# A change to a kernel

A Trainium2 kernel in Tile for eight cores. Each change is traced through the code before it is run; then its result is given, and at the end why.

## The inputs

From the reference program:

~~~python
D_MODEL = 1024
BATCH = 1
SEQ = 256
DEPTH = 1
D_MIX = D_MODEL
D_SSM = D_MIX // 2
D_ATTN = D_MIX - D_SSM
SSM_GROUP = 16
N_SSM_GROUPS = D_SSM // SSM_GROUP
SSM_STATE = 64
DT_MIN = 1e-3
DT_MAX = 1e-1
HEAD_DIM = 64
N_HEADS = D_ATTN // HEAD_DIM
MOBA_BLOCK = 256
MOBA_TOPK = 3
Q_CHUNK = 16
D_FF = -(-8 * D_MODEL // (3 * 256)) * 256
RMS_EPS = 1e-6
kernel_name = "hybrid_s5_moba_block"
_first_inputs = setup_float32
_narrow_inputs = setup_float32
~~~

The reference program's inputs, by name, type and shape, before any split over the cores:

~~~text
x: bfloat16 [1, 256, 1024]
g_pre_mix: bfloat16 [1, 1024]
w_in: bfloat16 [1, 1024, 2048]
ssm_a_re: bfloat16 [1, 32, 64]
ssm_a_im: bfloat16 [1, 32, 64]
ssm_log_dt: bfloat16 [1, 32]
ssm_b_re: bfloat16 [1, 32, 64, 16]
ssm_b_im: bfloat16 [1, 32, 64, 16]
ssm_c_re: bfloat16 [1, 32, 16, 64]
ssm_c_im: bfloat16 [1, 32, 16, 64]
ssm_d: bfloat16 [1, 32, 16]
w_glu: bfloat16 [1, 512, 512]
b_glu: bfloat16 [1, 512]
g_ssm_out: bfloat16 [1, 512]
g_attn_out: bfloat16 [1, 512]
w_out: bfloat16 [1, 1024, 1024]
g_post_mix: bfloat16 [1, 1024]
g_pre_ffn: bfloat16 [1, 1024]
w_gate: bfloat16 [1, 1024, 2816]
w_up: bfloat16 [1, 1024, 2816]
w_down: bfloat16 [1, 2816, 1024]
g_post_ffn: bfloat16 [1, 1024]
~~~

## The kernel

This version passes the check below. Lines that stand in the diff are not repeated here, as marked.

~~~python
# ... lines 1 to 4 stand in the diff
OP = mybir.AluOpType
AX = mybir.AxisListType
BF = mybir.dt.bfloat16
F32 = mybir.dt.float32
def input_shard_spec():
    a = ("core_a", "core_b", "hbm")
    spec = {n: (None, a, None) for n in ("ssm_a_re", "ssm_a_im", "ssm_d")}
    spec["ssm_log_dt"] = (None, a)
    for n in ("ssm_b_re", "ssm_b_im", "ssm_c_re", "ssm_c_im"):
        spec[n] = (None, a, None, None)
    spec["w_gate"] = (None, None, a)
    spec["w_up"] = (None, None, a)
    spec["w_down"] = (None, a, None)
    return spec
def kernel(tc, ins, outs):
    nc = tc.nc
    out = outs[0]
    V, S, P, T = nc.vector, nc.scalar, nc.gpsimd, nc.tensor
    EPS = 1e-6
    G8 = [list(range(8))]
    with (
        tc.sbuf_pool(name="sb", bufs=1) as sb,
        tc.psum_pool(name="ps", bufs=8) as pp,
    ):
        def psum(name, dt=F32):
            n = 512 if dt == F32 else 1024
            return pp.tile([128, n], dt, name=name, tag="bank")
        def tile(shape, dt, name):
            return sb.tile(shape, dt, name=name)
        YS = tile([128, 4, 32], BF, "YS")
        YA = tile([128, 4, 32], BF, "YA")
# ... lines 36 to 41 stand in the diff
        ar4 = tile([4, 2, 128], BF, "ar4")
        ar = tile([128, 2, 4], F32, "ar")
        ldt = tile([128, 4], BF, "ldt")
        BA = tile([128, 4, 16], BF, "BA")
        BB = tile([128, 4, 16], BF, "BB")
        gpre = tile([128, 8], BF, "gpre")
        cc = tile([64, 2, 128], BF, "cc")
        dsk = tile([64, 1], BF, "dsk")
        wgl = tile([128, 4, 512], BF, "wgl")
        wo = tile([128, 8, 1024], BF, "wo")
        bgl = tile([128, 512], BF, "bgl")
        gsa = tile([128, 2, 4], BF, "gsa")
        xo = tile([128, 256], BF, "xo")
        gpm = tile([128, 256], BF, "gpm")
        gffn = tile([128, 4, 2], BF, "gffn")
        wg = tile([128, 4, 704], BF, "wg")
# ... lines 58 to 110 stand in the diff
        V.memset(epst[:], EPS)
        onesf = tile([128, 128], F32, "onesf")
        V.memset(onesf[:], 1.0)
        onesb = tile([128, 32], BF, "onesb")
        V.memset(onesb[:], 1.0)
        iz = tile([64, 192], BF, "iz")
        V.memset(iz[:], 0.0)
        HX = tile([128, 7, 4, 16], BF, "HX")
        V.memset(HX[:, 4:7], 0.0)
        VZ1 = tile([128, 4, 4, 64], BF, "VZ1")
        V.memset(VZ1[:], 0.0)
        mgn = tile([128, 5, 4], F32, "mgn")
        V.memset(mgn[:, 4, :], 1.0)
# ... lines 124 to 129 stand in the diff
        rbp = psum("rbp")
        qp = psum("qp")
        vp = psum("vp")
        def heat(dst, n):
            for _ in range(n):
                T.matmul(dst[:, 0:512], lhsT=wj[:, 0:128], rhs=wj[:], start=True, stop=True, skip_group_check=True)
        ss = tile([128, 2], F32, "ss")
# ... lines 137 to 222 stand in the diff
        V.tensor_tensor(L[:].rearrange("p a n g -> p a (n g)"), sc5[:],
                        mgn[:].rearrange("p n g -> p (n g)").unsqueeze(1).broadcast_to([128, 2, 20]), OP.mult)
        D = tile([128, 2, 16], F32, "D")
        Lf = L[:].rearrange("p a n g -> p a (n g)")
        V.tensor_tensor(D[:], Lf[:, :, 0:16], Lf[:, :, 4:20], OP.subtract)
        FA = tile([128, 2, 4, 4], F32, "FA")
        FB = tile([128, 2, 4, 4], F32, "FB")
        Dv = D[:].rearrange("p a (n g) -> p (a n) g", g=4)
        V.tensor_tensor(FA[:].rearrange("p a n g -> p (a n) g"), Dv, pa[:, 0].unsqueeze(1).broadcast_to([128, 8, 4]), OP.mult)
        V.tensor_tensor(FB[:].rearrange("p a n g -> p (a n) g"), Dv, pa[:, 1].unsqueeze(1).broadcast_to([128, 8, 4]), OP.mult)
        fr = tile([128, 4, 4], F32, "fr")
        fi = tile([128, 4, 4], F32, "fi")
        V.tensor_tensor(fr[:], FA[:, 0], FB[:, 1], OP.add)
        V.tensor_tensor(fi[:], FA[:, 1], FB[:, 0], OP.subtract)
        def co(c):
# ... lines 238 to 261 stand in the diff
                for l in range(2):
                    tau = 2 * h + l
                    for k in ks:
                        T.matmul(up[64 * l : 64 * l + 64, h * 64 : h * 64 + 64], lhsT=win[:, 4 * k, :],
                                 rhs=xT[:, k, tau * 64 : tau * 64 + 64], start=(k == 0 and h == 0), stop=(k == 7), skip_group_check=True)
            if q == 1:
                for h in range(2):
                    T.matmul(rbp[:, h * 128 : h * 128 + 128], lhsT=onesf[:], rhs=dg[:, h, :], start=True, stop=True)
            for k in ks:
                T.matmul(qp[:, 0:256], lhsT=win[:, 4 * k + 1 : 4 * k + 3, :].rearrange("p f c -> p (f c)"),
                         rhs=xT[:, k, :], start=(k == 0), stop=(k == 7), skip_group_check=True)
            for h in range(2):
# ... lines 274 to 280 stand in the diff
        W = tile([128, 2, 128], BF, "W")
        rb = tile([128, 4, 64], F32, "rb")
        S.copy(rb[:].rearrange("p t c -> p (t c)"), rbp[:, 0:256])
        S.copy(W[:].rearrange("p h m -> p (h m)"), wps[:, 0:256])
        Us = tile([128, 2, 64], BF, "Us")
        for l in range(2):
            sl = slice(64 * l, 64 * l + 64)
            V.tensor_tensor(Us[sl], up[sl, 0:128].rearrange("p (h c) -> p h c", h=2),
# ... lines 289 to 311 stand in the diff
            T.matmul(ep[:, 0:256], lhsT=W[:, h, :], rhs=UEf[h], start=(h == 0), stop=(h == 1), skip_group_check=True)
# ... lines 313 to 318 stand in the diff
                i0 = (3 - tau) + 2 * h
                own = tau // 2 == h
                if i0 + 2 <= 7:
                    T.matmul(o, lhsT=HXf[:, i0 * 64 : i0 * 64 + 128], rhs=CN, start=True, stop=not own, skip_group_check=True)
                if own:
                    l = tau % 2
                    T.matmul(o, lhsT=iz[:, 64 * (1 - l) : 64 * (1 - l) + 128], rhs=dD[:], start=False, stop=True, skip_group_check=True)
        m1 = tile([128, 256], F32, "m1")
        m2 = tile([128, 256], F32, "m2")
        mm = tile([128, 256], F32, "mm")
# ... lines 329 to 360 stand in the diff
            for h in range(2):
                T.matmul(yp[0:64, o : o + 64], lhsT=TT[:, h, tau, :], rhs=Us[:, h, :],
                         start=(tau == 0 and h == 0), stop=False, skip_group_check=True)
        for w_ in (wc, wn):
            for tau in range(4):
                o = tau * 64
# ... lines 367 to 389 stand in the diff
        for q in range(2):
            V.tensor_scalar_mul(pn[:, q, :], pe[:, q, :], rs[:, q : q + 1])
        ptp = psum("ptp", BF)
        for kt in range(2):
            for q in range(2):
                T.transpose(ptp[:, kt * 256 + q * 128 : kt * 256 + q * 128 + 128],
                            pn[:, q, kt * 128 : kt * 128 + 128], ident[:])
        pt = tile([128, 2, 256], BF, "pt")
        V.tensor_copy(pt[:].rearrange("p k q -> p (k q)"), ptp[:, 0:512])
# ... lines 399 to 415 stand in the diff
            mv = msum[:].rearrange("p (j i) -> p j i", j=4)
            P.affine_select(mv, mv, pattern=[[0, 4], [-1, 32]], compare_op=OP.not_equal, fill=1.0,
                            base=-32 * jj, channel_multiplier=1)
        perm = tile([128, 128], F32, "perm")
# ... lines 420 to 438 stand in the diff
            attg = tile([128, 4, 32], BF, "attg")
            V.tensor_tensor(attg[:], att, gsa[:, 1, :].unsqueeze(2).broadcast_to([128, 4, 32]), OP.mult)
            sqa = tile([128, 8, 32], BF, "sqa")
            V.scalar_tensor_tensor(sqa[:, 4:8], att, 4.0, att, OP.mult, OP.mult)
            glp = psum("glp")
            for e in range(4):
                o = glp[:, e * 32 : e * 32 + 32]
                T.matmul(o, lhsT=bgl[:].rearrange("p (m e) -> p e m", e=4)[:, e], rhs=onesb[:], start=True, stop=False)
                for g in range(4):
                    T.matmul(o, lhsT=wgl[:, g, :].rearrange("p (m e) -> p e m", e=4)[:, e], rhs=gel[:, g, :], start=False, stop=(g == 3))
            th_ = tile([128, 4, 32], F32, "th_")
            S.activation(th_[:].rearrange("p e i -> p (e i)"), glp[:, 0:128], AF.Tanh, scale=0.5)
            zg = tile([128, 4, 32], BF, "zg")
            V.scalar_tensor_tensor(zg[:], th_[:], 1.0, gelg[:], OP.add, OP.mult)
            z0 = tile([128, 4, 32], F32, "z0")
            V.scalar_tensor_tensor(z0[:], th_[:], 1.0, gel, OP.add, OP.mult)
            V.tensor_tensor(sqa[:, 0:4], z0[:], z0[:], OP.mult)
            ssp = psum("ssp")
            for y in (1, 0):
                for g in range(4):
                    for j in range(4):
                        T.matmul(ssp[32 * j : 32 * j + 32, y : y + 1], lhsT=sqa[:, 4 * y + g, :],
                                 rhs=onesb[:, 0:1], start=(g == 0), stop=(g == 3),
                                 skip_group_check=True, tile_position=(0, 32 * j))
            rst0 = tile([128, 2], F32, "rst0")
            S.activation(rst0[:], ssp[:, 0:2], AF.Sqrt, scale=1.0 / 2048, bias=epst[:])
            rst = tile([128, 2], F32, "rst")
            V.reciprocal(rst[:], rst0[:])
            oap = psum("oap")
            osp = psum("osp")
            for dst, src, y in ((oap, attg, 1), (osp, zg, 0)):
                for g in range(4):
                    for j in range(4):
                        T.matmul(dst[32 * j : 32 * j + 32, 0:256], lhsT=src[:, g, :],
                                 rhs=wo[:, 4 * y + g, j * 256 : j * 256 + 256], start=(g == 0), stop=(g == 3),
                                 skip_group_check=True, tile_position=(0, 32 * j))
            ya = tile([128, 256], F32, "ya")
            S.mul(ya[:], oap[:, 0:256], rst[:, 1:2])
            y = tile([128, 256], F32, "y")
            V.scalar_tensor_tensor(y[:], osp[:, 0:256], rst[:, 0:1], ya[:], OP.mult, OP.add)
            def rms_rows(srcs, nm, sel):
                col = tile([128, len(srcs)], F32, nm + "c")
                for i, s_ in enumerate(srcs):
                    jk = tile([128, 256], BF, nm + f"j{i}")
                    S.activation(jk[:, 0 : s_.shape[-1]], s_, AF.Square, accum_out=col[:, i : i + 1])
                rp = psum(nm + "p")
                for i in range(len(srcs)):
                    T.matmul(rp[:, 0:1], lhsT=sel[:], rhs=col[:, i : i + 1], start=(i == 0), stop=(i == len(srcs) - 1))
                m_ = tile([128, 1], F32, nm + "m")
                S.activation(m_[:], rp[:, 0:1], AF.Sqrt, scale=1.0 / 1024, bias=epst[:])
                r_ = tile([128, 1], F32, nm + "r")
                V.reciprocal(r_[:], m_[:])
                return r_
            ry = rms_rows([y[:]], "ry", msum)
            yg = tile([128, 256], F32, "yg")
            V.tensor_tensor(yg[:], y[:], gpm[:], OP.mult)
            x2 = tile([128, 256], F32, "x2")
            V.scalar_tensor_tensor(x2[:], yg[:], ry[:], xo[:], OP.mult, OP.add)
            xpp = psum("xpp")
            T.matmul(xpp[:, 0:256], lhsT=perm[:], rhs=x2[:], start=True, stop=True)
            x2p = tile([128, 256], F32, "x2p")
            V.tensor_copy(x2p[:], xpp[:, 0:256])
            rx = rms_rows([x2[:]], "rx", msum)
            h2 = tile([128, 128, 2], BF, "h2")
            V.tensor_scalar_mul(h2[:].rearrange("p c t -> p (c t)"), x2[:], rx[:])
            H = [tile([128, 128], BF, f"H{t}") for t in range(2)]
            for t in range(2):
                hp = psum(f"hp{t}", BF)
                T.transpose(hp[:, 0:128], h2[:, :, t], ident[:])
                V.tensor_tensor(
                    H[t][:].rearrange("p (j i) -> p j i", j=4), hp[:, 0:128].rearrange("p (j i) -> p j i", j=4),
                    gffn[:, :, t].unsqueeze(2).broadcast_to([128, 4, 32]), OP.mult)
                send(1 + t, HA[t][:], H[t][:], repeat="R p f -> S p R f")
            fw = [(0, 128, 2), (1, 128, 2), (256, 96, 1)]
            gup = [psum(f"gup{f}") for f in range(3)]
            for t in range(2):
                for f, (f0, fn, fst) in enumerate(fw):
                    for u, wt in enumerate((wg, wup)):
                        for j in range(4):
                            T.matmul(gup[f][0:fn, u * 256 : u * 256 + 256],
                                     lhsT=wt[:, j, t * 352 + f0 : t * 352 + f0 + (fn - 1) * fst + 1 : fst],
                                     rhs=HA[t][:, :, 32 * j : 32 * j + 32],
                                     start=(t == 0 and j == 0 and u == 0), stop=(t == 1 and j == 3),
                                     skip_group_check=True)
            fT = [tile([128, 256], BF, f"fT{f}") for f in range(3)]
            for f, (f0, fn, fst) in enumerate(fw):
                sg = tile([128, 256], F32, f"sg{f}")
                S.activation(sg[0:fn], gup[f][0:fn, 0:256], AF.Silu)
                V.tensor_tensor(fT[f][0:fn], sg[0:fn], gup[f][0:fn, 256:512], OP.mult)
            fo = psum("fo")
            for t in range(2):
                pt_ = tile([128, 8, 32, 4], BF, f"pw{t}")
                for j in range(4):
                    dp = psum(f"dp{t}{j}")
                    m = 2 * j + t
                    for f, (f0, fn, fst) in enumerate(fw):
                        T.matmul(dp[:, 0:256], lhsT=wd[0:fn, f, m * 128 : m * 128 + 128],
                                 rhs=fT[f][0:fn], start=(f == 0), stop=(f == 2))
                    dv = dp[:, 0:256].rearrange("p (s i) -> p s i", s=8)
                    if j % 2:
                        S.copy(pt_[:, :, :, j], dv)
                    else:
                        V.tensor_copy(pt_[:, :, :, j], dv)
                send(3 + t, PR[t][:], pt_[:].rearrange("p s i j -> p s (i j)"), rearrange="R p S f -> S p R f")
            for t in range(2):
                for r in range(8):
                    T.matmul(fo[:, t * 128 : t * 128 + 128], lhsT=PR[t][:, r, :], rhs=ident[:],
                             start=(r == 0), stop=(r == 7))
            rf = rms_rows([fo[:, 0:128], fo[:, 128:256]], "rf", msum2)
            fg = tile([128, 256], F32, "fg")
            V.tensor_tensor(fg[:], fo[:, 0:256], gpf[:], OP.mult)
            o_ = tile([128, 256], BF, "o_")
            V.scalar_tensor_tensor(o_[:], fg[:], rf[:], x2p[:], OP.mult, OP.add)
            send(5, OG[:], o_[:], repeat="R p f -> S p R f")
            nc.sync.dma_start(out=out[0].rearrange("(r i) (j c) -> (i j) r c", r=8, j=4), in_=OG[:])
~~~

## The check

Each version is built for the chip and then run in the instruction-level simulator with its race detector on. The run must end, and the outputs must be finite and agree with the reference within bounds. A version can fail by a data race, a semaphore race, a deadlock, NaN or inf, wrong values, a read of memory that it has not written, or a refusal by the build. The simulator fills memory that was never written with NaN and refuses most reads of bytes that still belong to an earlier tile. Tile gives a tile its slot at its first write; tiles of one tag take their slots in the order in which the code first writes them, while other ready work may be reordered; a deadlock over slots is found when the kernel is built.

## Change 1, to the kernel above

~~~diff
--- before.py
+++ after.py
@@ -1,4 +1,5 @@
 import math
+from contextlib import ExitStack
 import concourse.bass as bass
 from concourse import mybir
 AF = mybir.ActivationFunctionType
@@ -36,6 +37,17 @@
         HA = [tile([128, 8, 128], BF, f"HA{t}") for t in range(2)]
         PR = [tile([128, 8, 128], BF, f"PR{t}") for t in range(2)]
         OG = tile([128, 8, 256], BF, "OG")
+        stack = ExitStack()
+        ccx = stack.enter_context(tc.collective(
+            replica_groups=G8, sems=7,
+            shared_outs=[YS[:], YA[:], HA[0][:], HA[1][:], PR[0][:], PR[1][:], OG[:]]))
+        sems = ccx.sems
+        def send(i, dst, src, **kw):
+            inc = ccx.remote_dma_broadcast_einops(dst, src, remote_sem=sems[i], **kw)
+            ccx.wait_inc(sems[i], inc, acquire=[dst])
+        E = mybir.EngineType
+        order = ExitStack()
+        order.enter_context(tc.manual_schedule(engines={E.PE, E.DVE, E.Activation, E.SP, E.Pool}))
         x = ins["x"][0]
         xs = tile([128, 2, 1024], BF, "xs")
         win = tile([128, 32, 64], BF, "win")
@@ -58,53 +70,70 @@
         wup = tile([128, 4, 704], BF, "wup")
         wd = tile([128, 3, 1024], BF, "wd")
         gpf = tile([128, 256], BF, "gpf")
+        scl = tile([128, 4], F32, "scl")
+        V.memset(scl[:, 1:2], math.pi / 2)
+        V.memset(scl[0:64, 0:1], 6.2831850)
+        V.memset(scl[64:128, 0:1], -6.2831850)
+        V.memset(scl[0:64, 2:3], 1.0)
+        V.memset(scl[64:128, 2:3], -1.0)
+        nsg, hpi = scl[:, 2:3], scl[:, 1:2]
+        warm = tile([128, 1], F32, "warm")
+        S.activation(warm[:], hpi, AF.Sin)
         xv = x.rearrange("(c h l) d -> h l c d", h=2, l=2)
         nc.sync.dma_start(out=xs[:, 0, :], in_=xv[0])
+        S.dma_start(out=xs[:, 1, :], in_=xv[1])
         S.dma_start(out=ldt[:], in_=ins["ssm_log_dt"][0].partition_broadcast(128))
-        S.dma_start(out=xs[:, 1, :], in_=xv[1])
         for q, n in enumerate(("ssm_a_re", "ssm_a_im")):
             S.dma_start(out=ar4[:, q, :].rearrange("g (r p) -> g r p", r=2),
                         in_=ins[n][0].unsqueeze(1).broadcast_to([4, 2, 64]))
-        S.dma_start(out=cc[:, 0, 0:64], in_=ins["ssm_c_re"][0].rearrange("g h p -> (g h) p"))
-        S.dma_start(out=cc[:, 0, 64:128], in_=ins["ssm_c_im"][0].rearrange("g h p -> (g h) p"))
         pid = nc.sync.partition_id()
         wi = ins["w_in"][0].rearrange("(p k) (f c) -> p (k f) c", k=8, f=4)
-        for q in range(2):
+        def wload(q):
             nc.sync.dma_start(out=win[:, 16 * q : 16 * q + 16, :],
                               in_=wi[:, 16 * q : 16 * q + 16, bass.ds(pid * 64, 64)])
-        nc.sync.dma_start(out=dsk[:], in_=ins["ssm_d"][0].rearrange("g (h o) -> (g h) o", o=1))
+        wload(0)
+        nc.sync.dma_start(out=cc[:, 0, 0:64], in_=ins["ssm_c_re"][0].rearrange("g h p -> (g h) p"))
+        nc.sync.dma_start(out=cc[:, 0, 64:128], in_=ins["ssm_c_im"][0].rearrange("g h p -> (g h) p"))
+        wload(1)
         nc.sync.dma_start(out=wgl[:], in_=ins["w_glu"][0].rearrange("(p g) e -> p g e", g=4))
+        wov = ins["w_out"][0].rearrange("(y p g) e -> y p g e", y=2, g=4)
+        nc.sync.dma_start(out=wo[:, 0:4, :], in_=wov[0])
         nc.sync.dma_start(out=gsa[:, 0, :], in_=ins["g_ssm_out"][0].rearrange("(p g) -> p g", g=4))
         nc.sync.dma_start(out=gsa[:, 1, :], in_=ins["g_attn_out"][0].rearrange("(p g) -> p g", g=4))
-        wov = ins["w_out"][0].rearrange("(y p g) e -> y p g e", y=2, g=4)
-        for y in (1, 0):
-            nc.sync.dma_start(out=wo[:, 4 * y : 4 * y + 4, :], in_=wov[y])
         V.memset(bgl[:], 0.0)
         nc.sync.dma_start(out=bgl[0:1, :], in_=ins["b_glu"][:, :])
+        nc.sync.dma_start(out=wo[:, 4:8, :], in_=wov[1])
+        nc.sync.dma_start(out=xo[:], in_=x[bass.ds(pid * 32, 32), :].rearrange("i (j c) -> j i c", j=4))
+        nc.sync.dma_start(out=gpm[:], in_=ins["g_post_mix"][0].rearrange("(j c) -> j c", j=4).unsqueeze(1).broadcast_to([4, 32, 256]))
+        nc.sync.dma_start(out=gffn[:], in_=ins["g_pre_ffn"][0].rearrange("(j c t) -> c j t", j=4, t=2))
+        nc.sync.dma_start(out=gpf[:], in_=ins["g_post_ffn"][0].rearrange("(j c) -> j c", j=4).unsqueeze(0).broadcast_to([32, 4, 256]))
         ident = tile([128, 128], BF, "ident")
         P.memset(ident[:], 0.0)
         P.affine_select(ident[:], ident[:], pattern=[[-1, 128]], compare_op=OP.not_equal,
                         fill=1.0, base=0, channel_multiplier=1)
         P.dma_start(out=gpre[:], in_=ins["g_pre_mix"][0].rearrange("(p k) -> p k", k=8))
-        P.dma_start(out=BA[0:64], in_=ins["ssm_b_re"][0].rearrange("g p h -> p g h"))
-        P.dma_start(out=BA[64:128], in_=ins["ssm_b_im"][0].rearrange("g p h -> p g h"))
+        P.dma_start(out=dsk[:], in_=ins["ssm_d"][0].rearrange("g (h o) -> (g h) o", o=1))
         kk = tile([128, 64], F32, "kk")
         P.iota(kk[:], pattern=[[4, 64]], base=0, channel_multiplier=0, allow_small_or_imprecise_dtypes=True)
         nn = tile([128, 5], F32, "nn")
         P.iota(nn[:], pattern=[[-1, 5]], base=4, channel_multiplier=0, allow_small_or_imprecise_dtypes=True)
+        kix = tile([128, 256], F32, "kix")
+        P.iota(kix[:], pattern=[[1, 4], [4, 64]], base=0, channel_multiplier=0, allow_small_or_imprecise_dtypes=True)
+        qix = tile([128, 2], F32, "qix")
+        for l in range(2):
+            P.iota(qix[64 * l : 64 * l + 64], pattern=[[2, 2]], base=l, channel_multiplier=4, allow_small_or_imprecise_dtypes=True)
+        mg = tile([128, 4], F32, "mg")
+        P.memset(mg[:], 1.0)
+        for l in range(2):
+            sl = slice(64 * l, 64 * l + 64)
+            P.affine_select(mg[sl], mg[sl], pattern=[[-16, 4]], compare_op=OP.is_ge, fill=0.0,
+                            base=0, channel_multiplier=1)
+            P.affine_select(mg[sl], mg[sl], pattern=[[16, 4]], compare_op=OP.is_ge, fill=0.0,
+                            base=15, channel_multiplier=-1)
+        wj = tile([128, 512], BF, "wj")
+        V.memset(wj[:], 0.0)
         ebase = tile([128, 4], F32, "ebase")
         V.memset(ebase[:], math.e)
-        wj = tile([128, 512], BF, "wj")
-        V.memset(wj[:], 0.0)
-        scl = tile([128, 4], F32, "scl")
-        V.memset(scl[0:64, 0:1], 6.2831850)
-        V.memset(scl[64:128, 0:1], -6.2831850)
-        V.memset(scl[:, 1:2], math.pi / 2)
-        V.memset(scl[0:64, 2:3], 1.0)
-        V.memset(scl[64:128, 2:3], -1.0)
-        nsg, hpi = scl[:, 2:3], scl[:, 1:2]
-        warm = tile([128, 1], F32, "warm")
-        S.activation(warm[:], scl[:, 1:2], AF.Sin)
         mhalf = tile([128, 2], F32, "mhalf")
         V.memset(mhalf[:], -0.5)
         epst = tile([128, 1], F32, "epst")
@@ -124,6 +153,11 @@
         identf = tile([128, 128], F32, "identf")
         V.tensor_copy(identf[:], ident[:])
         V.tensor_copy(iz[:, 64:128], ident[0:64, 0:64])
+        V.tensor_scalar_mul(kk[:], kk[:], 1.0 / (2 * math.pi))
+        V.tensor_scalar_mul(nn[:], nn[:], 1.0 / (2 * math.pi))
+        cmask = tile([128, 2, 256], BF, "cmask")
+        for q in range(2):
+            V.tensor_scalar(cmask[:, q, :], kix[:], qix[:, q : q + 1], -1.0e30, OP.is_gt, OP.mult)
         up = psum("up")
         xp = [psum(f"xp{q}", BF) for q in range(2)]
         cps = psum("cps", BF)
@@ -137,86 +171,85 @@
         junk = tile([128, 1024], BF, "junk")
         junk2 = tile([128, 1024], BF, "junk2")
         xT = tile([128, 8, 256], BF, "xT")
-        heat(up, 8)
-        for h in range(2):
-            S.activation((junk, junk2)[h][:], xs[:, h, :], AF.Square, accum_out=ss[:, h : h + 1])
+        def xtr(h):
             for k in range(8):
-                T.transpose(xp[k // 4][:, (k % 4) * 256 + h * 128 : (k % 4) * 256 + h * 128 + 128],
+                T.transpose(xp[h][:, k * 128 : k * 128 + 128],
                             xs[:, h, :].rearrange("s (c k) -> s k c", k=8)[:, k], ident[:])
+        heat(up, 6)
+        xtr(0)
+        for q in range(2):
+            T.transpose(cps[:, 128 + 4 * q : 132 + 4 * q], ar4[:, q, :], ident[0:4, 0:4])
+        xtr(1)
+        S.activation(junk[:], xs[:, 0, :], AF.Square, accum_out=ss[:, 0:1])
+        S.dma_start(out=BA[0:64], in_=ins["ssm_b_re"][0].rearrange("g p h -> p g h"))
+        S.dma_start(out=BA[64:128], in_=ins["ssm_b_im"][0].rearrange("g p h -> p g h"))
+        S.activation(junk2[:], xs[:, 1, :], AF.Square, accum_out=ss[:, 1:2])
         dt = tile([128, 4], F32, "dt")
         P.tensor_tensor(dt[:], ebase[:], ldt[:], OP.pow)
+        def xev(h):
+            V.tensor_tensor(
+                xT[:, 0:4, h * 128 : h * 128 + 128],
+                xp[h][:, 0:512].rearrange("p (k s) -> p k s", k=4),
+                gpre[:, 0:4].unsqueeze(2).broadcast_to([128, 4, 128]), OP.mult)
+        gprf = tile([128, 4], F32, "gprf")
+        V.tensor_copy(gprf[:], gpre[:, 4:8])
+        dD = tile([64, 64], BF, "dD")
+        V.tensor_scalar_mul(dD[:], ident[0:64, 0:64], dsk[:])
+        V.tensor_copy(ar[:].rearrange("p q g -> p (q g)"), cps[:, 128:136])
+        xev(0)
         sq = tile([128, 2, 4], F32, "sq")
         den = tile([128, 4], F32, "den")
         pa = tile([128, 2, 4], F32, "pa")
-        V.tensor_scalar_mul(nn[:], nn[:], 1.0 / (2 * math.pi))
-        V.tensor_scalar_mul(kk[:], kk[:], 1.0 / (2 * math.pi))
-        for q in range(2):
-            T.transpose(cps[:, 128 + 4 * q : 132 + 4 * q], ar4[:, q, :], ident[0:4, 0:4])
-        V.tensor_copy(ar[:].rearrange("p q g -> p (q g)"), cps[:, 128:136])
-        V.tensor_tensor(sq[:], ar[:], ar[:], OP.mult)
-        V.tensor_tensor(den[:], sq[:, 0], sq[:, 1], OP.add)
-        V.reciprocal(den[:], den[:])
-        V.tensor_tensor(pa[:], ar[:], den[:].unsqueeze(1).broadcast_to([128, 2, 4]), OP.mult)
-        gprf = tile([128, 4], F32, "gprf")
-        V.tensor_copy(gprf[:], gpre[:, 4:8])
-        def xev(h):
-            V.tensor_tensor(
-                xT[:, 0:4, h * 128 : h * 128 + 128],
-                xp[0][:].rearrange("p (k s) -> p k s", k=4)[:, :, h * 128 : h * 128 + 128],
-                gpre[:, 0:4].unsqueeze(2).broadcast_to([128, 4, 128]), OP.mult)
-        xev(0)
         tr = tile([128, 2, 4], F32, "tr")
-        V.tensor_tensor(tr[:], ar[:], dt[:].unsqueeze(1).broadcast_to([128, 2, 4]), OP.mult)
-        P.tensor_tensor(mgn[:, 3, :], ebase[:], tr[:, 0], OP.pow)
         a5 = tile([128, 20], F32, "a5")
         r5 = tile([128, 20], F32, "r5")
         f5 = tile([128, 20], F32, "f5")
         b5 = tile([128, 20], F32, "b5")
         MAGIC = 12582912.0
+        V.tensor_tensor(tr[:], ar[:], dt[:].unsqueeze(1).broadcast_to([128, 2, 4]), OP.mult)
+        P.tensor_tensor(mgn[:, 3, :], ebase[:], tr[:, 0], OP.pow)
+        V.tensor_tensor(sq[:], ar[:], ar[:], OP.mult)
         V.tensor_tensor(a5[:].rearrange("p (n g) -> p n g", g=4), tr[:, 1].unsqueeze(1).broadcast_to([128, 5, 4]),
                         nn[:].unsqueeze(2).broadcast_to([128, 5, 4]), OP.mult)
+        V.tensor_tensor(den[:], sq[:, 0], sq[:, 1], OP.add)
         V.tensor_scalar(r5[:], a5[:], MAGIC, MAGIC, OP.add, OP.subtract)
+        V.reciprocal(den[:], den[:])
         V.tensor_tensor(f5[:], a5[:], r5[:], OP.subtract)
+        V.tensor_tensor(pa[:], ar[:], den[:].unsqueeze(1).broadcast_to([128, 2, 4]), OP.mult)
         V.scalar_tensor_tensor(b5[:], f5[:], -1.0, f5[:], OP.mult, OP.max)
-        sc5 = tile([128, 2, 20], F32, "sc5")
-        S.activation(sc5[:, 1, :], f5[:], AF.Sin, scale=6.2831850)
-        S.activation(sc5[:, 0, :], b5[:], AF.Sin, scale=-6.2831850, bias=hpi)
-        xev(1)
-        for k in range(4, 8):
-            S.mul(xT[:, k, :], xp[1][:, (k - 4) * 256 : (k - 4) * 256 + 256], gprf[:, k - 4 : k - 3])
         ms = tile([128, 2], F32, "ms")
         V.tensor_scalar(ms[:], ss[:], 1.0 / 1024, EPS, OP.mult, OP.add)
         r1 = tile([128, 2], F32, "r1")
         P.tensor_tensor(r1[:], ms[:], mhalf[:], OP.pow)
+        sc5 = tile([128, 2, 20], F32, "sc5")
+        def xeva(h, k):
+            S.mul(xT[:, k, h * 128 : h * 128 + 128], xp[h][:, k * 128 : k * 128 + 128], gprf[:, k - 4 : k - 3])
+        xeva(0, 4)
+        xeva(0, 5)
+        S.activation(sc5[:, 1, :], f5[:], AF.Sin, scale=6.2831850)
+        S.activation(sc5[:, 0, :], b5[:], AF.Sin, scale=-6.2831850, bias=hpi)
+        xeva(0, 6)
+        xeva(0, 7)
+        xev(1)
+        for k in range(4, 8):
+            xeva(1, k)
+        V.tensor_copy(cc[:, 1, 0:64], cc[:, 0, 64:128])
+        V.tensor_copy(cc[:, 1, 64:128], cc[:, 0, 0:64])
+        V.tensor_scalar_mul(BB[0:64], BA[64:128], -1.0)
+        V.tensor_copy(BB[64:128], BA[0:64])
+        for q in range(2):
+            T.transpose(cps[:, q * 64 : q * 64 + 64], cc[:, q, :], ident[0:64, 0:64])
         aK = tile([128, 256], F32, "aK")
         rK = tile([128, 256], F32, "rK")
         P.tensor_tensor(
             aK[:].rearrange("p (g k) -> p g k", g=4),
             tr[:, 1].unsqueeze(2).broadcast_to([128, 4, 64]),
             kk[:].unsqueeze(1).broadcast_to([128, 4, 64]), OP.mult)
-        mg = tile([128, 4], F32, "mg")
-        P.memset(mg[:], 1.0)
-        for l in range(2):
-            sl = slice(64 * l, 64 * l + 64)
-            P.affine_select(mg[sl], mg[sl], pattern=[[-16, 4]], compare_op=OP.is_ge, fill=0.0,
-                            base=0, channel_multiplier=1)
-            P.affine_select(mg[sl], mg[sl], pattern=[[16, 4]], compare_op=OP.is_ge, fill=0.0,
-                            base=15, channel_multiplier=-1)
-        kix = tile([128, 256], F32, "kix")
-        P.iota(kix[:], pattern=[[1, 4], [4, 64]], base=0, channel_multiplier=0, allow_small_or_imprecise_dtypes=True)
-        qix = tile([128, 2], F32, "qix")
-        for l in range(2):
-            P.iota(qix[64 * l : 64 * l + 64], pattern=[[2, 2]], base=l, channel_multiplier=4, allow_small_or_imprecise_dtypes=True)
-        V.tensor_copy(cc[:, 1, 0:64], cc[:, 0, 64:128])
-        V.tensor_copy(cc[:, 1, 64:128], cc[:, 0, 0:64])
-        for q in range(2):
-            T.transpose(cps[:, q * 64 : q * 64 + 64], cc[:, q, :], ident[0:64, 0:64])
-        CA = tile([128, 4, 16], BF, "CA")
-        CB = tile([128, 4, 16], BF, "CB")
-        V.tensor_scalar_mul(CA[:].rearrange("p g h -> p (g h)"), cps[:, 0:64], nsg)
-        V.tensor_scalar_mul(CB[:].rearrange("p g h -> p (g h)"), cps[:, 64:128], -1.0)
-        V.tensor_scalar_mul(BB[0:64], BA[64:128], -1.0)
-        V.tensor_copy(BB[64:128], BA[0:64])
+        P.tensor_scalar(rK[:], aK[:], MAGIC, MAGIC, OP.add, OP.subtract)
+        P.tensor_tensor(aK[:], aK[:], rK[:], OP.subtract)
+        D0 = tile([128, 4, 64], F32, "D0")
+        P.tensor_copy(D0[:], mgn[:, 0, :].unsqueeze(2).broadcast_to([128, 4, 64]))
+        P.memset(D0[:, :, 0:1], 0.0)
         V.tensor_tensor(mgn[:, 2, :], mgn[:, 3, :], mgn[:, 3, :], OP.mult)
         V.tensor_tensor(mgn[:, 0:2, :], mgn[:, 2:4, :], mgn[:, 2, :].unsqueeze(1).broadcast_to([128, 2, 4]), OP.mult)
         L = tile([128, 2, 5, 4], F32, "L")
@@ -238,24 +271,30 @@
             return c.unsqueeze(3).broadcast_to([128, 4, 4, 16])
         def bt(m):
             return m[:].unsqueeze(1).broadcast_to([128, 4, 4, 16])
+        dg = tile([128, 2, 128], F32, "dg")
+        for h in range(2):
+            S.mul(dg[:, h, :], identf[:], r1[:, h : h + 1])
+        CA = tile([128, 4, 16], BF, "CA")
+        CB = tile([128, 4, 16], BF, "CB")
+        S.mul(CA[:].rearrange("p g h -> p (g h)"), cps[:, 0:64], nsg)
+        S.mul(CB[:].rearrange("p g h -> p (g h)"), cps[:, 64:128], -1.0)
         u1 = tile([128, 4, 4, 16], F32, "u1")
         u2 = tile([128, 4, 4, 16], F32, "u2")
         V.tensor_tensor(u1[:], bt(BA), co(fr[:]), OP.mult)
         V.tensor_tensor(u2[:], bt(BB), co(fi[:]), OP.mult)
         V.tensor_tensor(HX[:, 0:4], u1[:], u2[:], OP.add)
-        dg = tile([128, 2, 128], F32, "dg")
-        for h in range(2):
-            V.tensor_scalar_mul(dg[:, h, :], identf[:], r1[:, h : h + 1])
-        D0 = tile([128, 4, 64], F32, "D0")
+        sq8 = tile([128, 2], F32, "sq8")
+        V.tensor_scalar_mul(sq8[:], r1[:], 0.125)
+        nsq8 = tile([128, 2], F32, "nsq8")
+        V.tensor_scalar_mul(nsq8[:], r1[:], -0.125)
         v1 = tile([128, 4, 4, 16], F32, "v1")
         v2 = tile([128, 4, 4, 16], F32, "v2")
         P.tensor_tensor(v1[:], bt(CA), co(L[:, 0, 0:4]), OP.mult)
         P.tensor_tensor(v2[:], bt(CB), co(L[:, 1, 0:4]), OP.mult)
         for g in range(4):
             P.tensor_tensor(VZ1[:, g, :, 16 * g : 16 * g + 16], v1[:, :, g, :], v2[:, :, g, :], OP.add)
-        P.tensor_copy(D0[:], mgn[:, 0, :].unsqueeze(2).broadcast_to([128, 4, 64]))
-        P.memset(D0[:, :, 0:1], 0.0)
-        heat(qp, 4)
+        heat(qp, 3)
+        wps = psum("wps", BF)
         for q in range(2):
             ks = range(4 * q, 4 * q + 4)
             for h in range(2):
@@ -274,7 +313,6 @@
                 for k in ks:
                     T.matmul(vp[:, h * 64 : h * 64 + 64], lhsT=xT[:, k, h * 128 : h * 128 + 128],
                              rhs=win[:, 4 * k + 3, :], start=(k == 0 and h == 0), stop=(k == 7), skip_group_check=True)
-        wps = psum("wps", BF)
         for h in range(2):
             T.transpose(wps[:, h * 128 : h * 128 + 128],
                         HX[:, 2 * h : 2 * h + 2].rearrange("p t g h -> p (t g h)"), ident[:])
@@ -289,23 +327,18 @@
                             rb[:].rearrange("p (h l) c -> p l h c", l=2)[sl, l], OP.mult)
         UE = tile([128, 2, 4, 64], BF, "UE")
         for g in range(4):
-            if g < 3:
-                V.tensor_scalar_mul(UE[:, :, g, :], Us[:], mg[:, g : g + 1])
-            else:
-                S.mul(UE[:, :, g, :], Us[:], mg[:, g : g + 1])
-        V.tensor_scalar(rK[:], aK[:], MAGIC, MAGIC, OP.add, OP.subtract)
-        V.tensor_tensor(aK[:], aK[:], rK[:], OP.subtract)
-        V.scalar_tensor_tensor(rK[:], aK[:], -1.0, aK[:], OP.mult, OP.max)
+            V.tensor_scalar_mul(UE[:, :, g, :], Us[:], mg[:, g : g + 1])
+        qT = tile([64, 256], BF, "qT")
+        kT = tile([64, 256], BF, "kT")
+        vs = tile([128, 2, 64], BF, "vs")
+        S.copy(qT[:], qp[0:64, 0:256])
         COSt = tile([128, 256], BF, "COSt")
         SINt = tile([128, 256], BF, "SINt")
+        S.activation(SINt[:], aK[:], AF.Sin, scale=scl[:, 0:1])
+        S.activation(rK[:], aK[:], AF.Abs)
         S.activation(COSt[:], rK[:], AF.Sin, scale=-6.2831850, bias=hpi)
-        S.activation(SINt[:], aK[:], AF.Sin, scale=scl[:, 0:1])
         COS, SIN = COSt[:], SINt[:]
-        dD = tile([64, 64], BF, "dD")
-        V.tensor_scalar_mul(dD[:], ident[0:64, 0:64], dsk[:])
-        tps = psum("tps")
-        HXf = HX[:].rearrange("p t g h -> p (t g h)")
-        CN = CA[:].rearrange("p g h -> p (g h)")
+        V.tensor_tensor(kT[:], qp[64:128, 0:256], rb[:].rearrange("p t c -> p (t c)")[64:128], OP.mult)
         ep = psum("ep")
         UEf = [UE[:, h].rearrange("p g c -> p (g c)") for h in range(2)]
         for h in range(2):
@@ -313,6 +346,14 @@
         for h in range(2):
             T.matmul(ep[0:64, 256:512], lhsT=W[:, h, 64:128], rhs=UEf[h], start=(h == 0), stop=(h == 1), skip_group_check=True)
             T.matmul(ep[64:128, 256:512], lhsT=W[:, h, 0:64], rhs=UEf[h], start=(h == 0), stop=(h == 1), skip_group_check=True)
+        sp = psum("sp")
+        for q in range(2):
+            o = sp[:, q * 256 : q * 256 + 256]
+            T.matmul(o, lhsT=ident[:], rhs=cmask[:, q, :], start=True, stop=False, skip_group_check=True)
+            T.matmul(o, lhsT=qT[:, q * 128 : q * 128 + 128], rhs=kT[:], start=False, stop=True, skip_group_check=True)
+        tps = psum("tps")
+        HXf = HX[:].rearrange("p t g h -> p (t g h)")
+        CN = CA[:].rearrange("p g h -> p (g h)")
         for h in range(2):
             for tau in range(4):
                 o = tps[:, (h * 4 + tau) * 64 : (h * 4 + tau) * 64 + 64]
@@ -329,32 +370,29 @@
         V.tensor_tensor(m1[:], ep[:, 0:256], COS, OP.mult)
         V.tensor_tensor(m2[:], ep[:, 256:512], SIN, OP.mult)
         V.tensor_tensor(mm[:], m1[:], m2[:], OP.add)
+        mx = tile([128, 2], F32, "mx")
+        V.tensor_reduce(mx[:], sp[:].rearrange("p (q k) -> p q k", q=2), AX.X, OP.max)
+        nb = tile([128, 2], F32, "nb")
         ws = tile([128, 256], BF, "ws")
+        V.tensor_tensor(nb[:], mx[:], nsq8[:], OP.mult)
         V.tensor_tensor_scan(ws[:], D0[:].rearrange("p g k -> p (g k)"), mm[:], 0.0, OP.mult, OP.add)
-        qT = tile([64, 256], BF, "qT")
-        kT = tile([64, 256], BF, "kT")
-        vs = tile([128, 2, 64], BF, "vs")
-        S.copy(qT[:], qp[0:64, 0:256])
         TT = tile([128, 2, 4, 64], BF, "TT")
         for g in range(4):
             S.mul(TT[:].rearrange("p a t (g h) -> p (a t) g h", g=4)[:, :, g, :],
                   tps[:].rearrange("p (a g h) -> p a g h", g=4, h=16)[:, :, g, :], mg[:, g : g + 1])
+        pe = tile([128, 2, 256], BF, "pe")
+        sm = tile([128, 2], F32, "sm")
+        for q in range(2):
+            S.activation(pe[:, q, :], sp[:, q * 256 : q * 256 + 256], AF.Exp, bias=nb[:, q : q + 1],
+                         scale=sq8[:, q : q + 1], accum_out=sm[:, q : q + 1])
         for h in range(2):
             S.mul(vs[:, h, :], vp[:, h * 64 : h * 64 + 64], r1[:, h : h + 1])
         wc = tile([128, 4, 64], BF, "wc")
         wn = tile([128, 4, 64], BF, "wn")
+        wnf = wn[:].rearrange("p g k -> p (g k)")
         V.tensor_tensor(wc[:].rearrange("p g k -> p (g k)"), ws[:], COS, OP.mult)
-        wnf = wn[:].rearrange("p g k -> p (g k)")
         V.tensor_tensor(wnf[0:64], ws[64:128], SIN[64:128], OP.mult)
         V.tensor_tensor(wnf[64:128], ws[0:64], SIN[0:64], OP.mult)
-        V.tensor_tensor(kT[:], qp[64:128, 0:256], rb[:].rearrange("p t c -> p (t c)")[64:128], OP.mult)
-        cmask = tile([128, 2, 256], BF, "cmask")
-        for q in range(2):
-            V.tensor_scalar(cmask[:, q, :], kix[:], qix[:, q : q + 1], -1.0e30, OP.is_gt, OP.mult)
-        sq8 = tile([128, 2], F32, "sq8")
-        V.tensor_scalar_mul(sq8[:], r1[:], 0.125)
-        nsq8 = tile([128, 2], F32, "nsq8")
-        V.tensor_scalar_mul(nsq8[:], r1[:], -0.125)
         yp = psum("yp")
         for tau in range(4):
             o = tau * 64
@@ -367,23 +405,6 @@
                 for g in range(4):
                     T.matmul(yp[0:64, o + 1 : o + 64], lhsT=VZ1[:, g, 3 - tau, :], rhs=w_[:, g, 0:63],
                              start=False, stop=(w_ is wn and g == 3 and tau == 3), skip_group_check=True)
-        Zs = tile([64, 8, 32], BF, "Zs")
-        Za = tile([64, 8, 32], BF, "Za")
-        S.activation(Zs[:].rearrange("p s (c t) -> p t (s c)", t=4), yp[0:64, 0:256].rearrange("p (t c) -> p t c", t=4), AF.Gelu_apprx_tanh)
-        sp = psum("sp")
-        for q in range(2):
-            o = sp[:, q * 256 : q * 256 + 256]
-            T.matmul(o, lhsT=ident[:], rhs=cmask[:, q, :], start=True, stop=False, skip_group_check=True)
-            T.matmul(o, lhsT=qT[:, q * 128 : q * 128 + 128], rhs=kT[:], start=False, stop=True, skip_group_check=True)
-        mx = tile([128, 2], F32, "mx")
-        V.tensor_reduce(mx[:], sp[:].rearrange("p (q k) -> p q k", q=2), AX.X, OP.max)
-        nb = tile([128, 2], F32, "nb")
-        V.tensor_tensor(nb[:], mx[:], nsq8[:], OP.mult)
-        pe = tile([128, 2, 256], BF, "pe")
-        sm = tile([128, 2], F32, "sm")
-        for q in range(2):
-            S.activation(pe[:, q, :], sp[:, q * 256 : q * 256 + 256], AF.Exp, bias=nb[:, q : q + 1],
-                         scale=sq8[:, q : q + 1], accum_out=sm[:, q : q + 1])
         rs = tile([128, 2], F32, "rs")
         V.reciprocal(rs[:], sm[:])
         pn = tile([128, 2, 256], BF, "pn")
@@ -399,17 +420,10 @@
         op = psum("op")
         for kt in range(2):
             T.matmul(op[0:64, 0:256], lhsT=vs[:, kt, :], rhs=pt[:, kt, :], start=(kt == 0), stop=(kt == 1))
-        S.copy(Za[:].rearrange("p s (c t) -> p t (s c)", t=4), op[0:64, 0:256].rearrange("p (t c) -> p t c", t=4))
-        P.tensor_copy(wg[0:1, 0, 0:1], Zs[0:1, 0, 0:1])
-        nc.sync.dma_start(out=xo[:], in_=x[bass.ds(pid * 32, 32), :].rearrange("i (j c) -> j i c", j=4))
-        nc.sync.dma_start(out=gpm[:], in_=ins["g_post_mix"][0].rearrange("(j c) -> j c", j=4).unsqueeze(1).broadcast_to([4, 32, 256]))
-        nc.sync.dma_start(out=gffn[:], in_=ins["g_pre_ffn"][0].rearrange("(j c t) -> c j t", j=4, t=2))
-        nc.sync.dma_start(out=gpf[:], in_=ins["g_post_ffn"][0].rearrange("(j c) -> j c", j=4).unsqueeze(0).broadcast_to([32, 4, 256]))
-        nc.sync.dma_start(out=wg[:], in_=ins["w_gate"][0].rearrange("(j c t) f -> c j (t f)", j=4, t=2))
-        nc.sync.dma_start(out=wup[:], in_=ins["w_up"][0].rearrange("(j c t) f -> c j (t f)", j=4, t=2))
-        wdv = ins["w_down"][0]
-        nc.sync.dma_start(out=wd[:, 0:2, :], in_=wdv[0:256, :].rearrange("(p f) d -> p f d", f=2))
-        nc.sync.dma_start(out=wd[0:96, 2, :], in_=wdv[256:352, :])
+        Zs = tile([64, 8, 32], BF, "Zs")
+        Za = tile([64, 8, 32], BF, "Za")
+        S.activation(Zs[:].rearrange("p s (c t) -> p t (s c)", t=4), yp[0:64, 0:256].rearrange("p (t c) -> p t c", t=4), AF.Gelu_apprx_tanh)
+        V.tensor_copy(Za[:].rearrange("p s (c t) -> p t (s c)", t=4), op[0:64, 0:256].rearrange("p (t c) -> p t c", t=4))
         msum = tile([128, 128], F32, "msum")
         P.memset(msum[:], 0.0)
         for jj in range(4):
@@ -420,19 +434,21 @@
         P.memset(perm[:], 0.0)
         mv = perm[:].rearrange("p (i j) -> p i j", j=4)
         P.affine_select(mv, mv, pattern=[[-1, 32], [-32, 4]], compare_op=OP.not_equal, fill=1.0, base=0, channel_multiplier=1)
-        msum2 = tile([128, 128], F32, "msum2")
-        P.memset(msum2[:], 1.0)
-        mv = msum2[:].rearrange("p (i j) -> p i j", j=4)
-        P.affine_select(mv, mv, pattern=[[-4, 32], [0, 4]], compare_op=OP.is_ge, fill=0.0, base=0, channel_multiplier=1)
-        P.affine_select(mv, mv, pattern=[[4, 32], [0, 4]], compare_op=OP.is_ge, fill=0.0, base=3, channel_multiplier=-1)
-        with tc.collective(replica_groups=G8, sems=7,
-                           shared_outs=[YS[:], YA[:], HA[0][:], HA[1][:], PR[0][:], PR[1][:], OG[:]]) as ccx:
-            sems = ccx.sems
-            def send(i, dst, src, **kw):
-                inc = ccx.remote_dma_broadcast_einops(dst, src, remote_sem=sems[i], **kw)
-                ccx.wait_inc(sems[i], inc, acquire=[dst])
+        order.close()
+        with stack:
             send(0, YS[:], Zs[:], rearrange="R (h g) S f -> S (R h) g f", sizes=dict(g=4, h=16))
             send(6, YA[:], Za[:], rearrange="R (h g) S f -> S (R h) g f", sizes=dict(g=4, h=16))
+            P.tensor_copy(wg[0:1, 0, 0:1], Za[0:1, 0, 0:1])
+            nc.sync.dma_start(out=wg[:], in_=ins["w_gate"][0].rearrange("(j c t) f -> c j (t f)", j=4, t=2))
+            nc.sync.dma_start(out=wup[:], in_=ins["w_up"][0].rearrange("(j c t) f -> c j (t f)", j=4, t=2))
+            wdv = ins["w_down"][0]
+            nc.sync.dma_start(out=wd[:, 0:2, :], in_=wdv[0:256, :].rearrange("(p f) d -> p f d", f=2))
+            nc.sync.dma_start(out=wd[0:96, 2, :], in_=wdv[256:352, :])
+            msum2 = tile([128, 128], F32, "msum2")
+            P.memset(msum2[:], 1.0)
+            mv = msum2[:].rearrange("p (i j) -> p i j", j=4)
+            P.affine_select(mv, mv, pattern=[[-4, 32], [0, 4]], compare_op=OP.is_ge, fill=0.0, base=0, channel_multiplier=1)
+            P.affine_select(mv, mv, pattern=[[4, 32], [0, 4]], compare_op=OP.is_ge, fill=0.0, base=3, channel_multiplier=-1)
             gel, att = YS[:], YA[:]
             gelg = tile([128, 4, 32], BF, "gelg")
             V.scalar_tensor_tensor(gelg[:], gel, 0.5, gsa[:, 0, :].unsqueeze(2).broadcast_to([128, 4, 32]), OP.mult, OP.mult)
~~~

### Trace

1. The diff, in order.
 - Imports ExitStack.
 - Opens `tc.collective` early (7 sems, `shared_outs` YS..OG), defines `send`, opens `tc.manual_schedule` on PE, DVE, Activation, SP and Pool.
 - Moves `scl` and `warm` up; reorders loads: `xs` half 1 before `ldt`, `cc` and the late `xo`, `gpm`, `gffn`, `gpf` loads to SP, `dsk` to Pool, `BA` to Activation.
 - Moves `kix`, `qix`, `mg`, the `kk`/`nn` scaling and `cmask` up.
 - Relays `xp[q]` from k-halves to row halves (`xtr`, `xev`, `xeva`).
 - Reorders the `tr`, `a5`, `r5`, `f5` chain; moves the `rK`/`aK` rounding and `D0` to Pool, ahead of the `mgn` products.
 - Moves `dg`, `CA`, `CB` to ScalarE; moves `sq8`, `nsq8`, `wps`, `qT`, `kT`, `sp`, `mx`, `nb`, `pe`; `Zs` goes later; `Za` goes to VectorE.
 - Closes the order, enters `with stack`, sends, then loads the FFN weights and builds `msum2`.

2. Collective and sends. Does `with stack` after `enter_context` close the collective too soon? Entering an ExitStack returns the stack itself, and its callbacks run at the end of the block, after `send(5, ...)`. `order.close()` comes before that, so the nesting is inner first. Indices used are 0, 6, 1, 2, 3, 4, 5: seven semaphores, each with one send. The sources `Zs` and `Za` are written before their sends. No early local reader of YS or YA is printed. This closes.

3. Early constants. `warm` reads `hpi = scl[:, 1:2]`, filled on all 128 partitions by `V.memset(scl[:, 1:2], math.pi / 2)` beforehand. `cmask` reads `kix` and `qix`; the iotas of `qix` cover partitions 0-63 and 64-127, and both precede it. `dD` reads `ident` and `dsk`; both are issued earlier on Pool. `kk` and `nn` are each scaled once, since the old scalings are removed. These close.

4. The `xp` relayout. `xtr(h)` writes `xp[h][:, k*128 : k*128+128]`. For k=0 that is 0:128, for k=4 it is 512:640, for k=7 it is 896:1024, which fits the 1024 bf16 of one 2 KiB bank. `xev(h)` reads 0:512 as (k=4, s=128) into `xT[:, 0:4, h*128:...]`. `xeva(h, k)` reads `k*128` for k=4..7 with `gprf[:, k-4]`, 0..3. For h=1, k=7 the destination is `xT[:, 7, 128:256]`. Every plane of `xT` is filled for both h, and the indices agree.

5. PSUM slots of tag "bank", eight. First writes in code order: `up` (heat), `xp0`, `cps`, `xp1`, `qp` (heat), `vp`, `rbp`, `wps`. That makes eight. `ep`, `sp` and `tps` need three releases. The last readers of `xp0` and `xp1` are `xev` and `xeva`; those of `cps` are the `S.mul` lines for `CA` and `CB`. All stand before `ep` in program order. `yp` follows the last readers of `up`, `rbp`, `wps` and `qp`; `ptp` and `op` follow as well, with `vs` ending `vp` beforehand. A fixed order on each engine therefore never puts a release behind the write that needs it. No slot cycle is found.

6. Engines and memories. Pool gets `P.tensor_scalar(rK[:], aK[:], MAGIC, MAGIC, OP.add, OP.subtract)` and the `aK` subtraction, operands all in SBUF; the Trainium skill's PSUM page bars GpSimd from PSUM, and no new Pool line touches it. `CA` and `CB` read PSUM `cps` from ScalarE, which that page allows. `V.tensor_tensor(kT[:], qp[64:128, ...], rb...[64:128])` has one PSUM input, and `nb` has none. The new `Za` copy on VectorE reads PSUM `op` and writes SBUF. Legal.

7. `mgn` and `D0`: who writes `mgn[:, 0, :]` before its first read? The tile is [128, 5, 4]. Writers in order:
 - `V.memset(mgn[:, 4, :], 1.0)` fills plane 4.
 - `P.tensor_tensor(mgn[:, 3, :], ebase[:], tr[:, 0], OP.pow)` fills plane 3.
 - Next in the new text, after the `aK` subtraction, comes `P.tensor_copy(D0[:], mgn[:, 0, :].unsqueeze(2).broadcast_to([128, 4, 64]))`, a read of plane 0.
 - Only below it stand `V.tensor_tensor(mgn[:, 2, :], mgn[:, 3, :], mgn[:, 3, :], OP.mult)` and `V.tensor_tensor(mgn[:, 0:2, :], mgn[:, 2:4, :], ...)`, which fill plane 2 and then planes 0 and 1.

8. Could an unseen line fill plane 0, or the tracked order turn the pair round? From the creation of `mgn` to the copy, the missing lines 124-129 and 137-222 stand in the diff with only those writes. Dependencies are taken from traced order: the copy comes first, so the later VectorE write becomes a write after a read and waits for Pool. No schedule puts the write before the read. In the old text the copy stood after `VZ1`, well behind the products; the move took it over its producer.

9. How far does it reach? Plane 0 is 4 fp32 per partition, unwritten, hence NaN in the simulator. `P.memset(D0[:, :, 0:1], 0.0)` clears only k=0 of each group, so k=1..63 keep the bad values. `V.tensor_tensor_scan(ws[:], D0..., mm[:], ...)` multiplies by them, and `wc`, `wn`, `yp` and `Zs` would follow. The first event is still the copy from unwritten bytes.

10. Remaining places. `rK` for COS: `S.activation(rK[:], aK[:], AF.Abs)` comes after Pool's use of `rK` and before the cosine. `sq8` and `nsq8` read `r1` after its write. `BB` reads `BA` after its DMAs in trace order. `sp` uses `qT`, `kT` and `cmask`, all written above it. `P.tensor_copy(wg[0:1, 0, 0:1], Za[0:1, 0, 0:1])` follows the `Za` copy, and the `wg` load follows it. These close.

11. Forecast: steps 7 and 8 give a fault certain on every schedule, a read by Pool of `mgn[:, 0, :]` before anything writes it. NaN further on is its consequence; no earlier race, deadlock or refusal was found. The expected failure is the read of unwritten memory.

Verdict before the run: it reads memory that it has not written, or goes out of bounds (chance of passing: 4 in 100).

### Result

The version read memory that it had not written, or went out of bounds.

~~~text
concourse.bass_interp.WorkerFailure: Worker process crashed during simulation: 3 (exit code 1), 4 (exit code 1), 5 (exit code 1), 6 (exit code 1), 7 (exit code 1), 8 (exit code 1)
Worker 3 raised RuntimeError: Attempt to read data for sbuf tensor mgn_203 (id: 51) accessed memory that's uninitialized
(The other workers' errors are in this exception's `raised`, and on stderr.)
~~~

## Trying a fix

Step 7 found this fault: `mgn_203` (id 51), named by worker 3, is the tile `mgn`, whose plane 0 `P.tensor_copy(D0[:], ...)` reads above both VectorE products. A repair has to put that copy below them, still on Pool.

~~~diff
--- before.py
+++ after.py
@@ -248,9 +248,9 @@
         P.tensor_scalar(rK[:], aK[:], MAGIC, MAGIC, OP.add, OP.subtract)
         P.tensor_tensor(aK[:], aK[:], rK[:], OP.subtract)
+        V.tensor_tensor(mgn[:, 2, :], mgn[:, 3, :], mgn[:, 3, :], OP.mult)
+        V.tensor_tensor(mgn[:, 0:2, :], mgn[:, 2:4, :], mgn[:, 2, :].unsqueeze(1).broadcast_to([128, 2, 4]), OP.mult)
         D0 = tile([128, 4, 64], F32, "D0")
         P.tensor_copy(D0[:], mgn[:, 0, :].unsqueeze(2).broadcast_to([128, 4, 64]))
         P.memset(D0[:, :, 0:1], 0.0)
-        V.tensor_tensor(mgn[:, 2, :], mgn[:, 3, :], mgn[:, 3, :], OP.mult)
-        V.tensor_tensor(mgn[:, 0:2, :], mgn[:, 2:4, :], mgn[:, 2, :].unsqueeze(1).broadcast_to([128, 2, 4]), OP.mult)
         L = tile([128, 2, 5, 4], F32, "L")
         V.tensor_tensor(L[:].rearrange("p a n g -> p a (n g)"), sc5[:],
~~~

The copy now follows the product that fills plane 0, so it waits for VectorE. That product needs only the earlier Pool `pow` into plane 3, so the fixed engine orders form no cycle. No tile, bank or semaphore is added. The remaining risk is a second fault that the crash hid, in the early collective, the manual schedule or the relaid `xp`; the printed reads all have earlier writers, so a pass is likely. Chance of passing: 85 in 100.

The patched version passed the check.

The run confirms that the moved copy was the fault and that no second one lay behind it in the check; the patched version was not run on a chip. The patch cures it and keeps `D0` on Pool ahead of `v1`. The forecast's "needs only the earlier Pool `pow`" is too narrow: the product also reads plane 2 from the squaring, and VectorE's fixed order puts both behind the `BB` lines. The words "still on Pool" are too strict as well: keeping the copy on Pool preserves the change, but the repair needs only that the copy stand below the product that fills plane 0.

## Why change 1 failed

The check refuses this read of never-written memory, and Tile draws its dependencies from the traced code: a reader traced above the sole writer of plane 0 waits for no producer, and the later write waits for the read instead. In the passing kernel both VectorE products stood well above the copy, which came after the `VZ1` loop.

A chip would be harmed as well (not run): `D0` would take whatever bytes lay there, and only column 0 of each group is cleared by the `P.memset`. The rest multiplies through `V.tensor_tensor_scan` into `ws` and on towards `Zs`.

The trace in hindsight. The forecast before the first run was right, by the real cause. Step 7 decided it by listing the writers of each plane of `mgn` in code order, and step 8 ruled out a schedule that reverses the pair. Step 5 holds: eight banks are first written up to `wps`, and `ep`, `sp` and `tps` need three releases, which `xp0`, `cps` and `xp1` give. The listing in step 1 is loose: the `xo`, `gpm`, `gffn` and `gpf` loads were on SP before and `D0` was on Pool before, so the change only moves them earlier. The patched version, alike elsewhere, passed with the same slots, collective nesting and Pool instructions.

To carry over. When a consumer is moved to an earlier place in the code, list the writers of exactly the slice it reads and confirm that those whose values it needs stand above it and cover the whole slice (a later overwrite may stand below); Tile orders accesses as traced and cannot supply a producer that is written later.
